# A change to a kernel

A Trainium2 kernel in raw Bass. Each change is traced through the code before it is run; then its result is given, and at the end why.

## The inputs

From the reference program:

~~~python
D_MODEL = 1024
BATCH = 1
SEQ = 512
DEPTH = 1
NSA_HEADS = 16
NSA_KV_GROUPS = 2
NSA_HEADS_PER_GROUP = NSA_HEADS // NSA_KV_GROUPS
NSA_HEAD_DIM = 64
CMP_BLOCK = 32
CMP_STRIDE = 16
CMP_HIDDEN = 256
SLC_BLOCK = 64
SLC_TOPN = 16
WINDOW = 512
Q_BLOCK = 128
ROPE_THETA = 500000.0
ROPE_DIM = NSA_HEAD_DIM // 4
FORCED_SCORE = 1.0e4
RET_HEADS = 8
RET_KEY_DIM = 64
RET_VAL_DIM = 128
RET_CHUNK = 128
RET_ROPE_THETA = 10000.0
D_FF = 2816
EPS = 1e-6
GN_EPS = 1e-5
NEG_INF = -1e30
NSA_Q_W = NSA_HEADS * NSA_HEAD_DIM
NSA_KV_W = NSA_KV_GROUPS * NSA_HEAD_DIM
NSA_GATE_W = 3 * NSA_HEADS
RET_QK_W = RET_HEADS * RET_KEY_DIM
RET_V_W = RET_HEADS * RET_VAL_DIM
IN_WIDTHS = (NSA_Q_W, NSA_KV_W, NSA_KV_W, NSA_KV_W, NSA_KV_W, NSA_KV_W, NSA_KV_W,
             NSA_GATE_W, RET_QK_W, RET_QK_W, RET_V_W, RET_V_W, 2 * D_MODEL)
D_IN = sum(IN_WIDTHS)
CHUNK = 64
SB_HEADS = 8
SB_HEAD_DIM = 64
SB_WIDTH = SB_HEADS * SB_HEAD_DIM
DA_HEADS = 4
DA_HEAD_DIM = 64
N_SUB = 3
NEG = -1e30
def setup_inputs(seed=0):
    out = dict(first_inputs(seed))
    for name, value in second_inputs(seed + 1).items():
        if name != "x":
            out[name + "_2"] = value
    return out
def setup_inputs(seed=0):
    import zlib
    import numpy as np
    out = dict(_drawn_inputs(seed))
    spreads = {}
    factors = {'ffn1_norm': 5.087,
     'mix_norm': 3.817,
     'cmp_pos_emb': 15.469,
     'ret_gn_gain': 22.806,
     'ffn2_norm': 19.424,
     'final_norm': 7.937,
     'b_ada_2': 3.785,
     'da_lambda_q1_2': 64.0,
     'da_lambda_k1_2': 64.0,
     'da_subln_2': 19.064,
     'norm_pre_2': 4.032,
     'norm_post_2': 4.082,
     'da_lambda_q2_2': 8.0,
     'da_lambda_k2_2': 7.623}
    for name, (base, spread) in spreads.items():
        noise = np.random.default_rng([zlib.crc32(name.encode()), seed]).standard_normal(out[name].shape)
        drawn = base * np.exp(spread * noise) if base else spread * noise
        out[name] = __import__('jax').numpy.asarray(drawn.astype(out[name].dtype))
    for name, factor in factors.items():
        out[name] = (out[name] * factor).astype(out[name].dtype)
    return out
~~~

## The kernel

This version passes the check below. Parts that the changes do not touch are left out, as marked.

~~~python
import math
from contextlib import ExitStack
import numpy as np
import concourse.bass as bass
from concourse import mybir
F32 = mybir.dt.float32
F32R = mybir.dt.float32r
BF16 = mybir.dt.bfloat16
ALU = mybir.AluOpType
ACT = mybir.ActivationFunctionType
AX = mybir.AxisListType
P = 128
T = 512
TB = T // P
D = 1024
KD = D // P
FF = 2816
KF = FF // P
EPS = 1e-6
GN_EPS = 1e-5
DH = 64
SCALE = DH ** -0.5
N_CMP = (T - 32) // 16 + 1
UNIT = 1024
RING = 4
# ... lines 26 to 34 left out
ADA_STAGES = ("a.ffn2", "b.ffn1")
DOWN_TILES = (8, 8, KF - 16)
VG_W = 2 * P + 48
NEG = -1.0e30
SPANS = {0: (0, T), 1: (T, T - P), 3: (2 * T - P, P), 2: (2 * T, T - 2 * P)}
SPAN_ORDER = (0, 1, 3, 2)
CMP_UNITS = (("g", 0), ("k", 0), ("k", 1), ("k", 2), ("k", 3), ("v", 0), ("v", 1), ("g", 1), ("v", 2), ("v", 3), ("g", 2),
             ("g", 3))
EARLY_GATES = 6
MERGE_B = [("gate", 3, 0), ("gate", 3, 1)] + [("both", _t, 0) for _t in range(4)]
for _t in range(4, KD):
    MERGE_B += [("gate", _t, 0), ("gate", _t, 1), ("both", _t, 0)]
RET_SPANS = (SPANS, {2: (5 * T // 2, T - 2 * P), 0: (3 * T, T), 1: (4 * T, T - P), 3: (5 * T - P, P)})
def stream_plan():
    ffn_up, ffn_down = ([UNIT] * 4, KF // 2), ([w * P for w in DOWN_TILES] * 4, 2)
    plan = [
        ("a.ffn1.up", *ffn_up), ("a.ffn1.down", *ffn_down),
        ("a.in.fm", [UNIT] * 4, 5), ("a.in.vg", [2 * VG_W] * 4, 1), ("a.in.vr", [UNIT] * 4, 2),
        ("a.cmp", [UNIT] * len(CMP_UNITS), 1), ("a.in.gr", [UNIT] * 4, 1),
        ("a.merge", [UNIT] * 4, 8), ("a.out", [UNIT] * 4, 2),
        ("a.ffn2.up", *ffn_up), ("a.ffn2.down", *ffn_down),
        ("b.ffn1.up", *ffn_up), ("b.ffn1.down", *ffn_down),
        ("b.in.fm", [UNIT] * 4, 4), ("b.in.tm", [UNIT] * 4, 2),
        ("b.gates", [UNIT] * EARLY_GATES, 1), ("b.merge", [UNIT] * len(MERGE_B), 1), ("b.out", [UNIT] * 4, 2),
        ("b.ffn2.up", *ffn_up), ("b.ffn2.down", *ffn_down),
    ]
    out, unit, off = {}, 0, 0
    for name, widths, n in plan:
        out[name] = dict(widths=widths, n=n, unit=unit, off=off)
        unit += len(widths) * n
        off += P * sum(widths) * n
    return out, unit, off
class Signals:
    def __init__(self, nc, stack, known):
        self.nc, self.stack, self.known = nc, stack, known
        self.made, self.sems, self.count = {}, {}, {}
    def sem(self, name):
        if name not in self.sems:
            self.sems[name] = self.stack.enter_context(self.nc.semaphore(name))
        return self.sems[name]
    def to(self, name, *event, by=1):
        self.count[name] = self.count.get(name, 0) + by
        assert (name, event) not in self.made, (name, event)
        self.made[name, event] = self.count[name]
        return by
    def at(self, name, *event):
        if self.known is None:
            return 1
        return self.known[name, event]
class Kernel:
    def __init__(self, nc, dram, out, known, stack):
        self.nc, self.dram, self.out, self.stack = nc, dram, out, stack
        self.plan, self.n_units, _ = stream_plan()
        self.signals = Signals(nc, stack, known)
        self.sem, self.to, self.at = self.signals.sem, self.signals.to, self.signals.at
        self.place_tiles()
    def place(self, offset, *specs):
        got = []
        for name, shape, dtype in specs:
            got.append(self.nc.alloc_sbuf_tensor_at(name, list(shape), dtype, offset=offset))
            offset += int(np.prod(shape[1:])) * (2 if dtype == BF16 else 4)
            offset = (offset + 31) // 32 * 32
        assert offset <= self.nc.sbuf_usable_end, (specs[0][0], offset)
        return got, offset
    def place_tiles(self):
        nc, place = self.nc, self.place
        start = (nc.sbuf_base + 63) // 64 * 64
        (self.hs, self.split), o = place(
            start, ("hs", [P, 2, KD, T], F32R), ("split_ring", [P, RING, 2, UNIT], F32R))
        top = nc.sbuf_usable_end - (KD * T + RING * UNIT) * 4 & ~63
        (self.x, self.raw), _ = place(top, ("x", [P, KD, T], F32), ("raw_ring", [P, RING, UNIT], F32))
        (self.ones, self.ident, self.ident_bf, self.causal_bf, self.strict_bf, self.vecs, self.coef,
         self.mod, self.b_ada, self.c_silu, self.small, self.tiny, self.rs_in), squares = place(
            o, ("ones", [P, P], F32), ("ident", [P, P], F32), ("ident_bf", [P, P], BF16),
            ("causal_bf", [P, P], BF16), ("strict_bf", [P, P], BF16), ("vecs", [P, 12, KD], F32),
            ("coef", [P, 7, KD], F32), ("mod", [P, 9 * KD], F32), ("b_ada_t", [P, 9 * KD], F32),
            ("c_silu", [P, KD], F32), ("small", [P, 96], F32), ("tiny", [P, 16], F32),
            ("rs_in", [P, T], F32))
        assert squares % 64 == 0
        self.neg_lam = self.coef[:, 6, 4:5]
# ... lines 115 to 121 stand in the diff
        self.ada_w, self.ada_acc = (ada_w[:, 0, :], ada_w[:, 1, :], self.sq[:, 1, :]), (self.rs_in, self.ssq)
        self.ps = self.stack.enter_context(nc.psum_tensor("ps", [P, 8, T], F32))
        self.vec = lambda j: self.vecs[:, j, :]
        self.h_parts = (self.hs[:, 0], self.hs[:, 1])
        self.lam = self.rs_in[:, 0:384].rearrange("p (a n) -> p a n", n=64)
        self.rs, self.eps, self.col_in = self.sq[:, 0, :], self.tiny[:, 14:15], self.coef[:, 6, 0:4]
        (pqr, self.vg, self.gates, self.vr), _ = place(
            region, ("pqr", [P, 20, T], F32), ("vg", [P, TB, 5, DH + 1], F32), ("gates", [P, TB, 54], F32),
            ("vr", [P, TB, D], F32))
        after_vg = region + 20 * T * 4 + TB * (5 * (DH + 1) + 54) * 4 + 32 & ~31
        after_vr = after_vg + TB * D * 4
        self.pqr, self.pq, self.pr = pqr, pqr[:, 0:12, :], pqr[:, 12:20, :]
        (self.cos_r, self.sin_r, self.perm_r, self.decay, self.sd, self.bn, o_ret), ret_end = place(
            after_vr, ("cos_r", [P, T], F32), ("sin_r", [P, T], F32), ("perm_r", [P, P], F32),
            ("decay", [P, 2, T], F32), ("decayed", [P, 2, 5 * T // 2], F32), ("bn", [P, TB, 6], F32),
            ("o_ret", [P, TB, P], F32))
        self.mv = self.small[:, 32:48].rearrange("p (a b c) -> p a b c", a=2, c=2)
        self.o_ret = (o_ret, self.ssq[:, :].rearrange("p (b n) -> p b n", b=TB))
        self.ret_roped = ((self.tmp[:, 0, :], self.tmp[:, 1, :]), (self.tmp[:, 2, :], self.tmp[:, 3, :]))
        self.ret_cos = (self.sq[:, 0, :], self.sq[:, 1, :])
        tables = top - 8064 & ~63
        assert ret_end <= tables
        (self.pos, self.w2, self.cos_n, self.sin_n, self.perm_n, self.cmp_cos, self.cmp_sin, self.cmp_bias,
         self.cmp_mask), _ = place(
            tables, ("pos", [P, 2, 16], F32), ("w2", [P, 2, 2, 64], F32), ("cos_n", [P, T], F32), ("sin_n", [P, T], F32),
            ("perm_n", [P, P], F32), ("cmp_cos", [P, 32], F32), ("cmp_sin", [P, 32], F32),
            ("cmp_bias", [P, 8, 32], F32), ("cmp_mask", [P, 8, 32], F32))
        (self.kc_raw, self.kc, self.vc, self.pc, self.pct), behind = place(
            after_vg, ("kc_raw", [P, N_CMP], F32), ("kc", [P, N_CMP], F32), ("vc", [P, 2, P], F32),
            ("pc", [P, 8, 32], F32), ("pct", [P, 2 * P], F32))
        zone = behind
        (self.q_parts_n, self.k_hi_n, self.k_lo_n, self.prob_n, self.kc_wide, q_rope), end = place(
            zone, ("q_parts", [P, 2, 2, T], F32R), ("k_hi", [P, 4, T], F32R), ("k_lo", [P, 4, T], F32R),
            ("prob", [P, 2, 5 * T // 2], F32), ("kc_wide", [P, P], F32), ("q_rope", [P, T], F32))
        assert end <= tables + 1152 and tables + 8064 <= top
        self.q_rope = lambda t: q_rope[:, :] if t > 0 else self.pq[:, 0, :]
        wide = 16 * 2 * N_CMP
        (cx_k,), end = place(after_vr, ("cx_k", [P, wide], F32))
        assert end <= after_vr + 2 * T * 4
        (cx_v,), end = place(squares + 3 * T * 4, ("cx_v", [P, wide], F32))
        (cxs_k_hi,), _ = place(squares, ("cxs_k_hi", [P, wide], F32R))
        (cxs_k_lo,), _ = place(zone + 4 * T * 4 // 2, ("cxs_k_lo", [P, wide], F32R))
        (cxs_v, self.hid_rows), end = place(
            zone + 12 * T * 4, ("cxs_v", [P, 2, wide], F32R), ("hid_rows", [2 * N_CMP, 2, 2 * P], F32))
        assert end <= zone + 17 * T * 4
        (self.hid,), end = place(zone + 17 * T * 4, ("hid", [P, 2, 2, 2 * N_CMP], F32))
        assert end <= tables
        self.cx, self.cxs = (cx_k[:, :], cx_v[:, :]), ((cxs_k_hi[:, :], cxs_k_lo[:, :]), (cxs_v[:, 0, :], cxs_v[:, 1, :]))
        (self.pt_n,), end = place(squares, ("turned", [P, 2, 3 * self.PT_AT + T], F32))
        assert end <= region
        (self.scratch_n,), _ = place(region + 8 * T * 4, ("rope_scratch", [P, T], F32))
# ... lines 173 to 182 stand in the diff
        (self.p2, self.v_sb, self.v_d), behind = place(
            region, ("p2", [P, 18, T], F32), ("v_sb", [P, TB, 4, P], F32), ("v_d", [P, TB, 4, P], F32))
        (self.prob_b,), end = place(squares, ("prob_b", [P, 2, 5 * T // 2], F32))
        assert end <= region
        (self.q_parts_b, self.k_hi_b, self.k_lo_b), parts = place(
            behind, ("q_parts_b", [P, 2, 2, T], F32R), ("k_hi_b", [P, 4, T], F32R), ("k_lo_b", [P, 4, T], F32R))
        (self.sb_work, self.sp_hi, self.sp_lo, self.tri), _ = place(
            parts, ("sb_work", [P, 5 * T // 2], F32), ("sp_hi", [P, 5 * T // 2], F32R),
            ("sp_lo", [P, 5 * T // 2], F32R), ("tri", [P, 2, P], F32R))
        (self.prob_d, self.distance, self.slope, self.mean), end = place(
            squares, ("prob_d", [P, 2, 5 * T // 2], F32), ("distance", [P, T], F32R), ("slope", [P, 2, P], F32R),
            ("mean", [P, P], F32))
        assert end <= region
        (self.pt_d, self.gained, self.sq_d, self.rstd_d), _ = place(
            parts, ("turned_d", [P, 3 * self.PT_AT + T], F32), ("gained", [P, T], F32), ("sq_d", [P, T], F32),
            ("rstd_d", [P, T], F32))
        self.slopes = self.p2[:, 17, 0:8]
        (self.da_out,), _ = place(region + 8 * T * 4, ("da_out", [P, 2, 4, T], F32R))
        (self.sb_out,), _ = place(region, ("sb_out", [P, 2, 4, T], F32R))
# ... lines 202 to 208 stand in the diff
        nc, ph = self.nc, self.plan[name]
        widths = ph["widths"]
        g, w = ph["unit"] + t * len(widths) + u, widths[u]
        start = ph["off"] + P * (t * sum(widths) + sum(widths[:u]))
        if g >= RING:
            nc.sync.wait_ge(self.sem("unit_lo"), g - RING + 1)
        nc.sync.dma_start(self.raw[:, g % RING, 0:w], self.dram["wstream"][start:start + P * w]
                          .rearrange("(p n) -> p n", p=P)).then_inc(self.sem(f"unit_landed{g % RING}"), 16)
    def sp_stage(self, name):
        for t in range(self.plan[name]["n"]):
            for u in range(len(self.plan[name]["widths"])):
                self.sp_unit(name, t, u)
    def act_split(self, g):
        if g >= self.n_units:
            return
        nc, s = self.nc, g % RING
        nc.scalar.wait_ge(self.sem(f"unit_landed{s}"), 16 * (g // RING + 1))
        if g >= RING:
            nc.scalar.wait_ge(self.sem("unit_used"), g - RING + 1)
        nc.scalar.activation(self.split[:, s, 0, :], self.raw[:, s, :], ACT.Copy).then_inc(self.sem("unit_hi"), 1)
    def pool_split(self, g):
        if g >= self.n_units:
            return
        nc, s = self.nc, g % RING
        nc.gpsimd.wait_ge(self.sem("unit_hi"), g + 1)
        nc.gpsimd.tensor_tensor(self.split[:, s, 1, :], self.raw[:, s, :], self.split[:, s, 0, :].bitcast(F32),
                                ALU.subtract).then_inc(self.sem("unit_lo"), 1)
    def units(self, name):
        ph = self.plan[name]
        per = len(ph["widths"])
        return [(t, u, ph["unit"] + t * per + u) for t in range(ph["n"]) for u in range(per)]
    def three_passes(self, out, w_at, x_hi, x_lo, slot, first, last, weight_moves=False):
        w_hi, w_lo = self.split[:, slot, 0, w_at], self.split[:, slot, 1, w_at]
        for j, (w, x) in enumerate(((w_hi, x_hi), (w_hi, x_lo), (w_lo, x_hi))):
            lhs, rhs = (x, w) if weight_moves else (w, x)
            mm = self.nc.tensor.matmul(out, lhs, rhs, start=first and j == 0, stop=last and j == 2)
        return mm
    LATE = ("a.ffn1", "a.in", "a.ffn2")
    POOL_TILES = (1, 3, 5)
    def pe_columns(self, src, bank, col, start, stop):
        for b in range(TB):
            mm = self.nc.tensor.matmul(self.ps[:, bank + b, col:col + 1], src[:, b * P:(b + 1) * P], self.ones[:, 0:1],
                                       start=start, stop=stop, skip_group_check=True)
        return mm
    def pe_hold(self, n, bank=2):
        half = T // 2
        for _ in range(n):
            self.nc.tensor.matmul(self.ps[:, bank, half:T].rearrange("p (a n) -> p a n", n=P), self.ident_bf[:, :],
                                  self.ident_bf[:, :].unsqueeze(1).to_broadcast([P, 2, P]), start=True, stop=True)
    def pe_sums_ahead(self, n):
        nc, sem, at = self.nc, self.sem, self.at
        nc.tensor.wait_ge(sem("ssq"), at("ssq", n, KD - 2))
        self.pe_columns(self.ssq, 4, 0, True, False)
        if n == "a.final":
            nc.tensor.wait_ge(sem("ssq_gained"), at("ssq_gained", n, KD - 2))
            self.pe_columns(self.tmp[:, 2, :], 4, 1, False, False)
    def pe_mean_square(self, n):
        nc, sem, to, at = self.nc, self.sem, self.to, self.at
        if n in self.LATE:
            self.pe_sums_ahead(n)
        nc.tensor.wait_ge(sem("squared"), at("squared", n, KD - 1))
        self.pe_columns(self.sq[:, (KD - 1) % 2, :], 4, 0, False, True).then_inc(
            sem("mean_square"), to("mean_square", n))
    def pe_mean_square_again(self, n):
        nc, sem, to, at = self.nc, self.sem, self.to, self.at
        for j in range(KD):
            nc.tensor.wait_ge(sem("x_squared"), at("x_squared", n, j))
            nc.tensor.matmul(self.ps[:, 0, :], self.ones[:, :], self.tmp[:, j % 4, :], start=j == 0,
                             stop=j == KD - 1).then_inc(sem("x_summed"), to("x_summed", n, j))
        self.pe_hold(3)
        nc.tensor.wait_ge(sem("rs"), at("rs", n))
        for b in range(TB):
            mm = nc.tensor.matmul(self.ps[:, 1, b:b + 1], self.sq[:, 1, b * P:(b + 1) * P], self.ones[:, 0:1], start=True,
                                  stop=True)
        mm.then_inc(sem("mean_square"), to("mean_square", n))
    def pe_rows(self, n, bank, diag):
        nc, sem, to, at = self.nc, self.sem, self.to, self.at
        nc.tensor.wait_ge(sem("diagonal"), at("diagonal", n))
        nc.tensor.matmul(self.ps[:, bank, :], self.ones[:, :], diag, start=True, stop=True).then_inc(
            sem("rstd_rows"), to("rstd_rows", n))
# ... lines 289 to 432 left out
    def pe_ffn(self, pre, in_front=None, hook=None):
# ... lines 434 to 459 left out
        for t, u, g in self.units(pre + ".down"):
# ... lines 461 to 469 left out
            for j in range(DOWN_TILES[part]):
                if t == 0 and mt == 0:
                    nc.tensor.wait_ge(sem("act_lo"), at("act_lo", pre, (k0 + j) // 2, (k0 + j) % 2))
                mm = self.three_passes(self.ps[:, mt, :], slice(j * P, (j + 1) * P), self.a_s[:, 0, k0 + j, :],
                                       self.a_s[:, 1, k0 + j, :], g % RING, k0 + j == 0, k0 + j == KF - 1)
            mm.then_inc(sem("unit_used"), 1)
    def act_ffn(self, pre, residual):
# ... lines 477 to 481 left out
        for t, u, g in self.units(pre + ".up"):
# ... lines 483 to 503 left out
            else:
                nc.scalar.wait_ge(sem("act_mul"), at("act_mul", pre, t, f))
                nc.scalar.activation(self.a_s[:, 0, 2 * t + f, :], self.tmp[:, 2 + f, :], ACT.Copy).then_inc(
# ... lines 507 to 514 left out
    def dve_ffn(self, pre, residual, hook=None):
# ... lines 516 to 520 left out
        for t, u, g in self.units(pre + ".up"):
# ... lines 522 to 547 left out
            nc.vector.tensor_tensor(self.a_s[:, 1, 2 * t + f, :], self.tmp[:, 2 + f, :],
                                    self.a_s[:, 0, 2 * t + f, :].bitcast(F32), ALU.subtract).then_inc(
# ... lines 550 to 1047 left out
    def act_ret_hi(self, tile, x):
        nc, sem, to, at = self.nc, self.sem, self.to, self.at
        nc.scalar.wait_ge(sem("gr_mul"), at("gr_mul", tile))
        nc.scalar.activation(self.ret_hi[:, tile, :], x, ACT.Copy).then_inc(sem("part_hi"), to("part_hi", "ret", tile))
    def act_gate_retention(self):
# ... lines 1053 to 1057 left out
        for t, u, g in self.units("a.in.gr"):
            self.act_split(g + LOOKAHEAD)
            for tile in (2 * u, 2 * u + 1):
                nc.scalar.activation(self.att_hi[:, tile, :], self.pq[:, tile, :], ACT.Copy).then_inc(
                    sem("part_hi"), to("part_hi", "att", tile))
            if u == 0:
                nc.scalar.wait_ge(sem("gr_mul"), at("gr_mul", 3))
# ... lines 1065 to 1074 left out
        nc.vector.tensor_tensor(out, gate, self.pr[:, tile, :], ALU.mult).then_inc(sem("gr_mul"), to("gr_mul", tile))
    def dve_part_lo(self, branch, tile, hi, lo, x):
        nc, sem, to, at = self.nc, self.sem, self.to, self.at
        nc.vector.wait_ge(sem("part_hi"), at("part_hi", branch, tile))
        nc.vector.tensor_tensor(lo[:, tile, :], x, hi[:, tile, :].bitcast(F32), ALU.subtract).then_inc(
            sem("part_lo"), to("part_lo", branch, tile))
    def dve_gate_retention(self):
# ... lines 1082 to 1084 left out
        for t, u, g in self.units("a.in.gr"):
            x = self.tmp[:, u, :]
            for tile in (2 * u, 2 * u + 1):
                self.dve_part_lo("att", tile, self.att_hi, self.att_lo, self.pq[:, tile, :])
            self.dve_part_lo("ret", u, self.ret_hi, self.ret_lo, self.pr[:, u, :])
# ... lines 1090 to 1092 left out
            self.dve_part_lo("ret", 4 + u, self.ret_hi, self.ret_lo, x)
# ... lines 1094 to 1096 left out
    def dve_compress(self):
# ... lines 1098 to 1122 left out
        for g in range(2):
            for h in range(2):
                row = 64 * h + 32 * g
                i = nc.vector.tensor_copy(self.vc[row:row + N_CMP, h, 64 * g:64 * g + 64],
# ... lines 1127 to 1211 left out
                    nc.tensor.wait_ge(sem("gr_mul"), at("gr_mul", k))
# ... lines 1213 to 1318 left out
    def pe_n_turn(self, p, i):
# ... lines 1320 to 1323 left out
        for kind, b, _ in self.SCORE_BANKS[i]:
# ... lines 1325 to 1329 left out
    def n_turned_copies(self, p, i):
        out, j = [], 0
        bank = self.ps[:, self.turn_bank("t", p, i), :]
        for kind, b, _ in self.SCORE_BANKS[i]:
# ... lines 1334 to 1534 left out
    def pool_n_scale(self, p):
        nc, sem, to, at = self.nc, self.sem, self.to, self.at
        for i in range(5):
            nc.gpsimd.wait_ge(sem("coef_n"), at("coef_n", p, (0, 0, 1, 1, 2)[i]))
            for kind, b, _ in self.SCORE_BANKS[i]:
# ... lines 1540 to 2124 left out
    def pe_merge(self):
        nc, sem, to, at = self.nc, self.sem, self.to, self.at
        parts = ((self.att_hi, self.att_lo), (self.ret_hi, self.ret_lo))
# ... lines 2128 to 2341 left out
    def dve_modulation(self, *stages):
        nc, sem, to, at = self.nc, self.sem, self.to, self.at
        nc.vector.wait_ge(sem("ada_out"), ADA_N if 2 in stages else ADA_HALF)
        for s in stages:
            _, scale, gate = (self.mod[:, (3 * s + j) * KD:(3 * s + j + 1) * KD] for j in range(3))
# ... lines 2347 to 2548 left out
def shape_constants():
# ... lines 2550 to 2566 left out
    cc, cs, _ = rope_table(DH // 4, 500000.0, ends)
# ... lines 2568 to 2657 left out
def kernel(**inputs):
# ... lines 2659 to 2664 left out
    for _ in range(2):
# ... lines 2666 to 2675 left out
~~~

## The check

Each version is built for the chip and then run in the instruction-level simulator with its race detector on. The run must end, and the outputs must be finite and agree with the reference within bounds. A version can fail by a data race, a semaphore race, a deadlock, NaN or inf, wrong values, a read of memory that it has not written, or a refusal by the build. The simulator fills memory that was never written with NaN and refuses most reads of bytes that still belong to an earlier tile.

## Change 1, to the kernel above

~~~diff
--- before.py
+++ after.py
@@ -115,7 +115,7 @@
         (self.sq, self.ssq, self.tmp), region = place(
             squares, ("sq", [P, 2, T], F32), ("ssq", [P, T], F32), ("tmp", [P, 4, T], F32))
         (self.y1,), _ = place(start, ("y_over_hs", [P, KD, T], F32))
-        (self.a_s,), behind = place(region, ("ffn_act", [P, 2, KF, T], F32R))
+        (self.a_s,), behind = place(region + 128, ("ffn_act", [P, 2, KF, T], F32R))
         (self.masks,), _ = place(behind, ("masks", [P, 2, P], F32))
         assert behind + 2 * ADA_CHUNK * 4 <= top
         (ada_w,), _ = place(behind, ("ada_w", [P, 2, ADA_CHUNK], F32))
@@ -173,10 +173,15 @@
         (self.half_n,), _ = place(region + 11 * T * 4, ("half_of_out", [P, T], F32))
         self.scratch_cmp = self.tmp[:, 2, :]
         self.early_gate = {0: self.ps[:, 0, :], 1: self.ps[:, 4, :], 2: self.pq[:, 9, :], 3: self.pq[:, 10, :]}
-        (mix_hi, self.ret_hi, mix_lo_1, self.ret_lo, self.att_hi, self.att_lo, mix_lo_2), _ = place(
-            region, ("mix_hi_a", [P, KD, T], F32R), ("ret_hi", [P, KD, T], F32R), ("mix_lo_a", [P, 4, T], F32R),
-            ("ret_lo", [P, KD, T], F32R), ("att_hi", [P, KD, T], F32R), ("att_lo", [P, KD, T], F32R),
-            ("mix_lo_a_end", [P, 2, T], F32R))
+        row = T * 4
+        (mix_hi,), _ = place(region + 32, ("mix_hi_a", [P, KD, T], F32R))
+        (self.ret_hi,), _ = place(region + KD * row + 64, ("ret_hi", [P, KD, T], F32R))
+        (mix_lo_1,), _ = place(region + 2 * KD * row + 128, ("mix_lo_a", [P, 4, T], F32R))
+        (self.ret_lo,), _ = place(region + (2 * KD + 4) * row + 192, ("ret_lo", [P, KD, T], F32R))
+        (self.att_hi,), _ = place(region + (3 * KD + 4) * row + 256, ("att_hi", [P, KD, T], F32R))
+        (self.att_lo,), _ = place(region + (4 * KD + 4) * row + 320, ("att_lo", [P, KD, T], F32R))
+        (mix_lo_2,), merge_end = place(region + (5 * KD + 4) * row + 384, ("mix_lo_a_end", [P, 2, T], F32R))
+        assert merge_end <= top
         (mix_lo_3,), _ = place(squares + 5 * T * 4, ("mix_lo_a_tmp", [P, 2, T], F32R))
         self.mix_parts = {"a": ([mix_hi[:, j, :] for j in range(KD)],
                                       [lo[:, j, :] for lo in (mix_lo_1, mix_lo_2, mix_lo_3) for j in range(lo.shape[1])])}
@@ -202,7 +207,7 @@
         (gate_b,), _ = place(region + 18 * T * 4, ("gate_b", [P, 4, T], F32))
         (gate_b_end,), _ = place(parts + (3 * self.PT_AT + 4 * T) * 4, ("gate_b_end", [P, T], F32))
         self.gate_b = [gate_b[:, j, :] for j in range(4)] + [self.p2[:, 16, :], gate_b_end[:, :]]
-        (mix_b,), _ = place(region + 28 * T * 4, ("mix_b", [P, 2, KD, T], F32R))
+        (mix_b,), _ = place(region + 28 * T * 4 + 128, ("mix_b", [P, 2, KD, T], F32R))
         self.mix_parts["b"] = tuple([mix_b[:, part, j, :] for j in range(KD)] for part in range(2))
         (self.y2,), _ = place(region, ("y_over_region", [P, KD, T], F32))
     def sp_unit(self, name, t, u):
~~~

### Trace

1. The diff, hunk by hunk.
- Hunk 1 moves `a_s` ("ffn_act", 44 rows of `T * 4` = 2048 bytes) to `region + 128`. `masks` and `ada_w`, placed at `behind`, move with it.
- Hunk 2 replaces one packed placement with seven separate ones. Their offsets from `region`, in rows plus bytes: mix_hi 0+32, ret_hi 8+64, mix_lo_1 16+128, ret_lo 20+192, att_hi 28+256, att_lo 36+320, mix_lo_2 44+384. It adds `assert merge_end <= top`.
- Hunk 3 moves `mix_b` to row 28+128.
- Semaphores, waits, PSUM banks, shapes and instruction order are unchanged.

2. Does any address break a build rule? Every shift is a multiple of 32 bytes, so the fp32-sized elements stay aligned. Shapes and engines are as before.

3. Does `merge_end <= top` hold? merge_end is region + 46·2048 + 384 = region + 94592.
- The passing assert `end <= tables + 1152` bounds top. after_vg is 40960 + 6064 + 32, rounded down to 47040.
- The five tiles from kc_raw to pct add 128 + 128 + 1024 + 1024 + 1024 = 3328, so zone is 50368.
- From q_parts to q_rope the sum is 8192·3 + 10240 + 512 + 2048 = 37376, which ends at 87744.
- So tables >= 86592 and top >= 94656 (relative to region, which the specs keep at a multiple of 32). 94592 fits.

4. Does `behind + 2 * ADA_CHUNK * 4 <= top` hold? behind is now 44·2048 + 128 = 90240, at least 4416 bytes under top. `ADA_CHUNK` is not printed. With 512 the sum is 94336, which fits; for other values the printed lines do not decide.

5. Do the seven merge tiles overlap one another? mix_hi ends at 8+32 and ret_hi starts at 8+64. ret_hi ends at 16+64 before 16+128. mix_lo_1 ends at 20+128 before 20+192. ret_lo ends at 28+192 before 28+256. att_hi ends at 36+256 before 36+320. att_lo ends at 44+320 before 44+384. They are disjoint.

6. What else lives on those bytes? `pqr` holds rows 0 to 19: `pq` is rows 0–11 and `pr[:, k]` is row 12+k. Before the change, ret_hi[tile] filled row 8+tile exactly, so ret_hi[4+u] covered exactly `pr[:, u]`. Now ret_hi[tile] covers row 8+tile from byte 64, plus the first 64 bytes (16 columns) of row 9+tile. The new spills of ret_hi into pr are:
- ret_hi[3] into pr[0];
- ret_hi[4], [5], [6] into pr[1], pr[2], pr[3];
- ret_hi[7] into pr[4].

7. Is pr[0] to pr[3] still live at those writes? The Vector loop says so for pr[1] to pr[3]. In trip u it runs `self.dve_part_lo("ret", u, self.ret_hi, self.ret_lo, self.pr[:, u, :])`, later `self.dve_part_lo("ret", 4 + u, self.ret_hi, self.ret_lo, x)` with x = tmp[u]. So pr[1] is read in trip 1, pr[2] in trip 2, pr[3] in trip 3. pr is also the source of the Scalar conversion for tiles 0–3, since ret_lo[u] is pr[u] minus ret_hi[u].

8. Trip u=0 under the old layout. ret_hi[4] overwrites pr[0]. `act_ret_hi` waits for gr_mul(4), which Vector produces from pr[4] after it has subtracted pr[0]; this is the inferred order, since lines 1090–1092 are left out. That closes the old overlay: only pr[0] died. The new layout also writes pr[1][0:16] here.

9. Trip u=0, new layout. ret_hi[4] is written once `sem("gr_mul")` has reached tile 4. Vector then meets part_lo("ret", 4), which waits for part_hi("ret", 4), so in trip 1 its read of pr[1] falls after the overwrite. That Vector read is ordered but sees the last 16 columns of ret_hi[4] in place of pr[1]. The value is wrong in every schedule. Trips 2 and 3 repeat this with pr[2] and pr[3]. At u=3 the spill lands in pr[4], already consumed by the gate product of tile 4.

10. Is there also an unordered pair? The Scalar lines after `nc.scalar.wait_ge(sem("gr_mul"), at("gr_mul", 3))` are left out, so both natural orders are followed.
- Tiles 0–3 converted together at u=0: ret_hi[3] writes pr[0][0:16], while Vector's part_lo("ret", 0) reads pr[0] after waiting only for part_hi("att", 0), ("att", 1) and ("ret", 0). Nothing orders the write of tile 3 against that read. The act side waits only for gr_mul(3). This is a race between engines.
- Tile u then 4+u in each trip: ret_hi[4] writes pr[1][0:16], and the Scalar conversion of tile 1 reads pr[1] in the next trip. The printed waits in between are gr_mul(1), already met, and the stream waits of `act_split`, none of them on part_hi("ret", 4). A read after a write on one engine has no semaphore between.

11. Does the ScalarE queue close the second case? The Trainium skill calls that queue strict FIFO, yet on VectorE it measures same-engine reads after writes going stale without a semaphore, and one ScalarE accumulator case too. Issue order is therefore not a completion claim, and the pair stays open.

12. mix_hi[j] spills into row j+1 of pq, which for j below 7 the att conversions have consumed by the merge; the merge lines are left out. The 256- and 320-byte shifts of att_hi and att_lo land on retention and NSA tiles and tables, which were overlaid already; their last readers are not printed. `mix_b` ends at row 44+128, and its neighbour `gate_b_end` depends on `PT_AT`, also unprinted. `a_s` moves as one block, with no printed conflict.

13. Weighing. The spill of ret_hi by 64 bytes into still-live pr rows is certain. In both plausible Scalar orders an unordered access to the same 64 bytes also appears, and the detector would report that before the final comparison. The forecast is a data race on pr/ret_hi.

Verdict before the run: it fails with a data race (chance of passing: 4 in 100).

### Result

The version failed with a data race.

~~~text
RaceCondition: Single-core race (core 0)
READ(pqr_73) without proper synchronization with prior op WRITE(ret_hi_115) which is Activation instruction #520, but this READ is only synchronized with Activation instructions through #519.
Prior Instruction I-19148 : ACT Activation wait:S[gr_mul]>=5 out=[dt.float32r@ret_hi_115_set+2048:[[4096, 128], [1, 512]]] in=[dt.float32@tmp_68_set:[[2048, 128], [1, 512]], 0, 1, 0] func=ActivationFunctionType.Copy  update:S[part_hi]++1
Current Instruction I-19155 : ACT Activation wait:S[gr_mul]>=2 out=[dt.float32r@ret_hi_115_set+512:[[4096, 128], [1, 512]]] in=[dt.float32@pqr_73_set+6656:[[10240, 128], [1, 512]], 0, 1, 0] func=ActivationFunctionType.Copy  update:S[part_hi]++1
~~~

## Trying a fix

Step 10, second case, found this: ret_hi_115+2048 is tile 4, and pqr_73+6656 is row 13, `pr[:, 1]`; I-19148 writes its first 64 bytes, I-19155 reads them. `ret_hi` needs its whole-row offset, and `mix_hi` must therefore end at row 8.

~~~diff
--- before.py
+++ after.py
@@ -175,6 +175,6 @@
         self.early_gate = {0: self.ps[:, 0, :], 1: self.ps[:, 4, :], 2: self.pq[:, 9, :], 3: self.pq[:, 10, :]}
         row = T * 4
-        (mix_hi,), _ = place(region + 32, ("mix_hi_a", [P, KD, T], F32R))
-        (self.ret_hi,), _ = place(region + KD * row + 64, ("ret_hi", [P, KD, T], F32R))
+        (mix_hi,), _ = place(region, ("mix_hi_a", [P, KD, T], F32R))
+        (self.ret_hi,), _ = place(region + KD * row, ("ret_hi", [P, KD, T], F32R))
         (mix_lo_1,), _ = place(region + 2 * KD * row + 128, ("mix_lo_a", [P, 4, T], F32R))
         (self.ret_lo,), _ = place(region + (2 * KD + 4) * row + 192, ("ret_lo", [P, KD, T], F32R))
~~~

Tile 4 + u of ret_hi again covers exactly pr[u], so no write reaches a later pr row, and mix_hi ends where ret_hi starts. The other five merge tiles stay apart, and the space total is unchanged. The remaining risk is the padding of ret_lo, att_hi, att_lo, mix_lo and mix_b: their bytes were overlaid before, but some last readers are not printed, so a second race could have been hidden. A pass is the likelier outcome. Chance of passing: 80 in 100.

The patched version passed the check.

The patched version passed (it was not run on a chip), so the race is gone. The patch cures the fault and gives up two of the seven merge shifts, those of `mix_hi` and `ret_hi`. The forecast's "no write reaches a later pr row" holds for `ret_hi` alone: `mix_lo_1` tile 0, at row 16 plus 128 bytes, still reaches `pr[:, 5]`. No run tested the other shifts one by one.

## Why change 1 failed

The rule comes from the message: for a read that follows a write to the same bytes, queue order on one engine does not count as synchronization there.

In the passing kernel tile 4 overwrote only `pr[:, 0]`. The `gr_mul` wait protected it, likely because Vector multiplies after subtracting `pr[:, 0]` (lines left out).

A chip's result would be wrong too (not run): Vector waits for `part_hi` of tile 4 before it subtracts `pr[:, 1]`, so it reads clobbered columns.

The trace in hindsight. The forecast was right. Step 10's second order, tile u then 4+u, decided it, and step 6 supplied the spill.

Step 13 is false in "to the same 64 bytes": the first order would clash in `pr[:, 0]`, the second in `pr[:, 1]`.

Recounted and holding: zone 50368, `merge_end` 94592 against 94656, and 16 columns.

Steps 8 and 10 rested on left-out lines. The result settles the Scalar order, since tile 4 comes before tile 1, so the first order of step 10 is not the real one. The wrong values of step 9 were not reached by the failing run; the patched version removes them with the same offset. The shifts of `a_s`, `att_hi`, `att_lo` and `mix_b`, left open in steps 4 and 12, remain in the patched version.

To carry over. When a tile that overlays another row for row is shifted by a few bytes, work out which neighbouring row each write now spills into, and check that every read that needs this row's old values comes before the write, and that a synchronization orders it there. On a chip, a read that comes after the write has completed gets the spilled bytes. If nothing but the queue orders that read after the write, it is also a race, even when both are on one engine.
